# A change to a kernel

A Trainium2 kernel in Tile. Each change is traced through the code before it is run; then its result is given, and at the end why.

## The inputs

From the reference program:

~~~python
D_MODEL = 1024
BATCH = 1
SEQ = 512
DEPTH = 1
CHUNK = 64
Q_BLOCK = 128
SB_HEADS = 8
SB_HEAD_DIM = 64
SB_WIDTH = SB_HEADS * SB_HEAD_DIM
HG_HEADS = 4
HG_HEAD_DIM = 128
HG_WIDTH = HG_HEADS * HG_HEAD_DIM
N_BRANCH = 2
D_FF = 4 * D_MODEL
IN_COLS = 3 * SB_WIDTH + 4 * HG_WIDTH + N_BRANCH * D_MODEL
EPS = 1e-6
DEPTH_2 = 2
GRID_W = 64
CTX_LEN = 256
N_MIXERS = 2
N_A = (DEPTH_2 + 1) // 2
N_B = DEPTH_2 // 2
MLA_HEADS = 8
QK_NOPE = 128
QK_ROPE = 64
V_DIM = 128
QK_DIM = QK_NOPE + QK_ROPE
Q_LORA = 384
KV_LORA = 256
ROPE_THETA = 10000.0
GM_CHUNK = 128
GM_GROUPS = 8
GM_HALF = 2 * D_MODEL
GM_GROUP_DIM = GM_HALF // GM_GROUPS
FFN_HIDDEN = 4 * D_MODEL
N_MOD = 6
_drawn_inputs = setup_inputs
def setup_inputs(seed=0):
    out = dict(first_inputs(seed))
    for name, value in second_inputs(seed + 1).items():
        if name != "x":
            out[name + "_2"] = value
    return out
def setup_inputs(seed=0):
    import zlib
    import numpy as np
    out = dict(_drawn_inputs(seed))
    spreads = {}
    factors = {'b_gate': 6.064,
     'lb_logits': 2.766,
     'hg_norm_g': 3.349,
     'ctx_2': 4.913,
     'norm_mix_g_2': 3.259,
     'mla_q_a_norm_2': 8.0,
     'mla_kv_a_norm_2': 8.0,
     'mla_q_norm_2': 8.0,
     'mla_k_norm_2': 8.0,
     'gm_ln_g_2': 5.454,
     'gm_ln_b_2': 24.207,
     'gm_bs_2': 5.698,
     'norm_ffn_g_2': 4.561}
    for name, (base, spread) in spreads.items():
        noise = np.random.default_rng([zlib.crc32(name.encode()), seed]).standard_normal(out[name].shape)
        drawn = base * np.exp(spread * noise) if base else spread * noise
        out[name] = __import__('jax').numpy.asarray(drawn.astype(out[name].dtype))
    for name, factor in factors.items():
        out[name] = (out[name] * factor).astype(out[name].dtype)
    return out
~~~

## The kernel

This version passes the check below. Parts that the changes do not touch are left out, as marked.

~~~python
from contextlib import ExitStack, contextmanager
import numpy as np
import concourse.bass as bass
import concourse.tile as tile
from concourse import mybir
F32 = mybir.dt.float32
F32R = mybir.dt.float32r
BF16 = mybir.dt.bfloat16
U8 = mybir.dt.uint8
U32 = mybir.dt.uint32
I32 = mybir.dt.int32
AF = mybir.ActivationFunctionType
ALU = mybir.AluOpType
AX = mybir.AxisListType
PSUM = bass.MemoryType.PSUM
T = 512
TC = 256
EPS = 1e-6
ORDER = """
H0f0 S0f1 S0f2 S0f0 S0a S0z0 S0t0 S0z1 S0z2 S0t1 S0t2 S0z3 S0z4 S0t3 S0v0 H0f1 H0f2 S0t4 H0f3 S1f2 H0a H0c S1f1
S0z5 S0z6 H0b H0d H0e H0l7 H0l4 H0l1 S1f0 H0l5 H0l2 S0t5 S0t6 H0l0 H0l6 H0l3 S0z7 H0o H0p H0r S0t7 S0v1 S1a S1z0
S1t0 S1z1 S1t1 S1z2 S1t2 S1z3 S1t3 S1z4 S1z5 S1v0 S1t4 S1t5 H2f2 S1z6 S1z7 S2f0 S1t6 S2f1 S1t7 S2f2 S1v1 S2a
S2z0 S2t0 S3f1 S2z1 H1f1 S2z2 S2z3 S2t1 S2t2 S2t3 H1f0 S2z4 S2z5 S2v0 S2t4 S2t5 S2z6 S3f0 S2z7 H3f3 S2t6 H1f2
S2t7 H1f3 H1a H1c S2v1 H1b H1d H1e H1l7 S3f2 S3a H1l3 H2f3 S3z0 H1l2 S3t0 S3z1 H1l4 H1l6 S3z2 H3f0 H1l0 S3t1
S3t2 S3z3 S3t3 S3z4 S3v0 H1l5 S3z5 S3t4 H1l1 S3t5 S3z6 S3t6 H2f1 H1o H1p B4 S3z7 S3t7 H2f0 H2a H1r H2c H2b H2d
H2e H2l7 H2l4 S3v1 H3f2 A0 B5 H2l6 G0 H2l1 A1 H3f1 G1 H2l5 H3a H2l0 H2l3 H2l2 H3c H3b H3d H3e H3l3 H3l2 H3l7 A2
H3l1 H3l0 G2 H3l4 A3 H3l6 G3 H3l5 H3o A6 H2o A4 H2p G4 H3p H2r A5 G5 G6 B0 H3r M0 B7 A7 G7 B1 B3 M1 B2 M2 M3 M4
B6 M5 M6 M7
"""
TAGS = dict(sb=6, hg=16, gate=7)
LATER = (15, 32, 14, 26, 7, 26, 8, 29, 8, 40, 10, 31, 14, 40, 5, 29)
ADA = ((2, 2, 3, 4, 5, 6, 8, 8, 9, 9, 10, 11, 12, 13, 14, 15, 18, 19, 20, 21, 22, 23, 25, 26, 27, 28, 29, 30, 31, 32, 33, 34, 36, 37, 38, 39, 40, 41, 42, 43, 44, 45, 46, 47, 48, 50, 51, 51), (9, 11, 13, 15, 17, 19, 21, 23, 25, 27, 29, 31, 33, 35, 37, 39, 41, 43, 45, 47, 49, 51, 53, 55))
WARM = 9
FAST = (True, True)
MIXED = ("m0 m1 m2 p0 m3 p1 m4 p2 m5 p3 m6 m7", "m0 m1 p0 m2 p1 m3 m4 p2 m5 p3 m6 m7")
HALF = (slice(0, TC), slice(TC, T))
LEVELS = (64, 32, 16, 8, 4, 2, 1)
COLS = (
    ("g1", 8), ("bg", 16), ("lba", 4), ("lbb", 4), ("hgg", 4), ("g2", 8), ("gf", 8),
    ("ab0", 48), ("ab1", 48), ("nm0", 8), ("nm1", 8), ("nf0", 8), ("nf1", 8),
    ("qan", 3), ("kvan", 2), ("qnn", 1), ("qnp", 1), ("knn", 1), ("knp", 1), ("lng", 16), ("lnb", 16),
)
COL = {}
# ... lines 44 to 47 left out
NCOL = _at
def cut(rs, c):
    return [(h[:, c], l[:, c]) for h, l in rs]
BANKS = dict(k="P", K="PO", q="P", Q="P", v="PO", t="O", a="O", w="P")
BEGIN = "a0 a1 z0 k0 k1 a2 k2 z2 q0 q1 z1 q2 n0 q3 v0 n1 Q2 Q0 K0 v1 K2 v2"
UNITS = ("s0 t0 s1 m0 v0* t1 v1* m1 v2* v3* p0 t2 v4* v5* K1* Q1* p1 o0 o1 o2 p2 o3",
         "t0 s0 k0 s1 t1 m0 m1 k1 t2 p0 p1 o4 k2 o5 p2",
         "s0 s1 t0 t1 n0 q0 m0 t2 q1 m1 p0 p1 p2 q2 q3",
         "t0 s0 s1 m0 m1 Q2 t1 Q0 w0 p0 K0 t2 K2 w1 p1 p2 n1 w2")
MAN = ""
TAIL = "t0 t1 t2 p0 p1 p2 w3"
ENG = dict(scale="P", kr="DP", kp="DP", pt="D", v="D", k="D", cos="P")
CTX = (20, 22, 25, 26, 27, 28, 30)
class Kernel:
    def __init__(self, ctx, tc, aps, tap=None):
        self.ctx, self.tc, self.nc, self.a = ctx, tc, tc.nc, aps
        self.tap = tap or (lambda *x: None)
    def S(self, n=T, dt=F32, name="t"):
        return self.sp.tile([128, n], dt, tag="s", name=name)
    def H(self, name="t"):
        return self.hp.tile([128, TC], F32, tag="h", name=name)
    def F(self, n=T, dt=F32, name="f", tag="f"):
        return self.fp.tile([128, n], dt, tag=tag, name=name, bufs=self.tags.get(tag))
    def P(self, name="ps"):
        return self.pp.tile([128, 512], F32, tag="ps", name=name)
    def O(self, name="po"):
        return self.pp.tile([128, 512], F32, tag="po", name=name)
    def Q(self, name="pq", tag="pq"):
        return self.pq.tile([128, 512], F32, tag=tag, name=name, bufs=self.banks[tag])
    @contextmanager
    def phase(self, name, banks, **tags):
        tc = self.tc
        with tc.tile_pool(name=f"f{name}", bufs=1, reuse_waits="tile") as self.fp, ExitStack() as es:
            self.tags, self.banks = tags, banks
            self.pq = es.enter_context(tc.tile_pool(name=f"q{name}", bufs=1, space=PSUM, reuse_waits="tile"))
            yield
    def col(self, name, i=0):
        c = COL[name] + i
        return self.cols[:, c:c + 1]
    def tt(self, out, a, b, op, eng=None):
        return (eng or self.nc.vector).tensor_tensor(out=out, in0=a, in1=b, op=op)
    def stt(self, out, a, s, b, op0, op1, eng=None):
        (eng or self.nc.vector).scalar_tensor_tensor(out=out, in0=a, scalar=s, in1=b, op0=op0, op1=op1)
    def act(self, out, x, func, scale=1.0, bias=0.0, **k):
        self.nc.scalar.activation(out=out, in_=x, func=func, scale=scale, bias=bias, **k)
    def split_into(self, hi, lo, x, gain=None, eng=None):
        nc = self.nc
        if gain is None:
            nc.scalar.copy(hi, x)
            self.tt(lo, x, hi.bitcast(F32), ALU.subtract, eng)
        else:
            self.act(hi, x, AF.Copy, scale=gain)
            self.stt(lo, x, gain, hi.bitcast(F32), ALU.mult, ALU.subtract)
    def split(self, x, gain=None, n=T, tag=None, eng=None):
        if tag is None:
            hi, lo = self.S(n, F32R, "hi"), self.S(n, F32R, "lo")
        else:
            hi, lo = self.F(n, F32R, "hi", tag), self.F(n, F32R, "lo", tag)
        self.split_into(hi, lo, x, gain, eng)
        return hi, lo
    def wraw(self, src):
        n = src.shape[-1]
        raw = self.wp.tile([128, 1024], F32, tag="wr", name="wr")[:, :n]
        self.last_load = self.nc.sync.dma_start(raw, src)
        return raw
    def wload(self, src):
        n = src.shape[-1]
        raw = self.wraw(src)
        hi = self.wp.tile([128, 1024], F32R, tag="wh", name="wh")[:, :n]
        lo = self.wp.tile([128, 1024], F32R, tag="wl", name="wl")[:, :n]
        self.split_into(hi, lo, raw)
        return hi, lo
    def wkeep(self, src, wide=False):
        raw, out = self.wraw(src), []
        if wide:
            return self.wsplit(self.split(raw, n=1024, tag="big"), 8)
        for i in range(2):
            w = self.split(raw[:, 512 * i:512 * i + 512], tag="f")
            out += self.wsplit(w, 4)
        return out
    def wsplit(self, w, k, c=128):
        hi, lo = w
        return [(hi[:, i * c:(i + 1) * c], lo[:, i * c:(i + 1) * c]) for i in range(k)]
    def mm3(self, out, ls, rs, start=True, stop=True, **k):
        n = len(ls)
        for i, ((lh, ll), (rh, rl)) in enumerate(zip(ls, rs)):
            for j, (l, r) in enumerate(((lh, rh), (lh, rl), (ll, rh))):
                self.nc.tensor.matmul(out, l, r, start=start and i == j == 0, stop=stop and i == n - 1 and j == 2, **k)
                self.tick(out.shape[-1])
    def region(self):
        self.due, self.open = [], self.tc.manual_schedule(engines={mybir.EngineType.PE})
        self.open.__enter__()
    def region_end(self):
        while self.due:
            self.due.pop(0)[1]()
        self.open.__exit__(None, None, None)
        self.due = self.open = None
    def later(self, n, f):
        self.due.append([n, f])
    def tick(self, n):
        if self.due:
            for d in self.due:
                d[0] -= n / 256
            for d in [d for d in self.due if d[0] <= 0]:
                self.due.remove(d)
                d[1]()
    def soon(self):
        return self.tc.high_priority(offset=400)
    def mm(self, out, l, r, start=True, stop=True):
        self.nc.tensor.matmul(out, l, r, start=start, stop=stop)
    def recip(self, out, x):
        self.nc.vector.reciprocal(out=out, in_=x)
    class Sum:
        def __init__(self, k, n=T, gains=None):
            self.k, self.n, self.gains, self.acc = k, n, gains, []
        def add(self, x, m=None):
# ... lines 164 to 176 left out
        def half(self, x, z, m):
            k, g = self.k, self.gains
            sq = k.H("sq")
            k.act(sq, x[:, HALF[z]], AF.Square)
            a = [y[:, HALF[z]] for y in self.acc]
            k.tt(a[0], a[0], sq, ALU.add)
            if g is not None:
                k.stt(a[1], sq, g[:, m, 1:2], a[1], ALU.mult, ALU.add)
        def collect(self, out, z):
            k, n = self.k, len(self.acc)
            for i, x in enumerate(self.acc):
                for t in range(2):
                    c = slice(TC * z + 128 * t, TC * z + 128 * t + 128)
                    r = k.ones[:, 0:2] if n == 1 else k.sel[:, 2 * i:2 * i + 2]
                    k.mm(out[:, 2 * t:2 * t + 2], x[:, c], r, i == t == 0, i == n - 1 and t == 1)
    def small(self, n=8, dt=F32, name="c"):
        return self.cp.tile([128, 16], dt, tag="c", name=name)[:, :n]
    def sums(self, acc, n=T, bank=None):
        ps = (bank or self.P)()
        for t in range(n // 128):
            self.mm(ps[:, 2 * t:2 * t + 2], acc[:, 128 * t:128 * t + 128], self.ones[:, 0:2])
        return ps[:, :n // 64]
    def rsqrt(self, out, x, d):
        v = self.nc.vector
        a = self.small(16, name="ra")[:, :x.shape[1]]
        v.tensor_scalar(out=a, in0=x, scalar1=1.0 / d, scalar2=EPS, op0=ALU.mult, op1=ALU.add)
        self.newton(out, a)
    def newton(self, out, a):
        b = self.small(16, name="rb")[:, :a.shape[1]]
        self.nc.vector.tensor_scalar(out=out.bitcast(I32), in0=a.bitcast(I32), scalar1=-0.5, scalar2=1597463007.0,
                                     op0=ALU.mult, op1=ALU.add)
        for _ in range(3):
            self.tt(b, out, out, ALU.mult)
            self.stt(b, b, -0.5, a, ALU.mult, ALU.mult)
            self.stt(out, b, 1.5, out, ALU.add, ALU.mult)
    def diag(self, c, n=T, i=0):
        k = n // 128
        d = self.S(n, name="diag")
        return d, self.tt(d.rearrange("p (k c) -> p k c", c=128), self.ident[:, None, :].to_broadcast([128, k, 128]),
                          c.rearrange("p (k two) -> p k two", two=2)[:, :, i:i + 1].to_broadcast([128, k, 128]), ALU.mult)
    def spread_diag(self, d, bank=None):
        ps, n = (bank or self.P)(), d.shape[-1]
        self.mm(ps[:, :n], self.ones, d)
        return ps[:, :n]
    def spread(self, c, n=T, bank=None, i=0):
        return self.spread_diag(self.diag(c, n, i)[0], bank)
    def rstd(self, acc, d, n=T, bank=None):
        c = self.small()[:, :n // 64]
        self.rsqrt(c, self.sums(acc, n, bank), d)
        return self.spread(c, n, bank)
    def mod_gain(self, norm, m, which):
        o = self.kp.tile([128, 8], F32, tag=f"mg{self.uid}", name="mg")
        self.uid += 1
        sc = m[:, 8 * which:8 * which + 8]
        c = COL[norm]
        self.stt(o, sc, 1.0, self.cols[:, c:c + 8], ALU.add, ALU.mult)
        return o
    def first(self, ps, ws, xs):
        for c in HALF:
            todo = [(i, x, p, w) for i, x in enumerate(cut(xs, c)) for p, w in zip(ps, ws)]
            for i, x, p, w in sorted(todo, key=lambda t: ps.index(t[2])) if c is HALF[1] else todo:
                self.mm3(p[:, c], w[i:i + 1], [x], i == 0, i == len(xs) - 1)
        self.region_end()
    def down(self, srcs, rs, bank, residual, sums, done, whole=4, begun={}, wide=False):
        for m in range(whole):
            ps = begun[m][0] if m in begun else bank()
# ... lines 243 to 265 left out
                def norm(z=z, cols=cols, when=when):
                    with self.soon():
                        sums.collect(cols, z)
                        then = done(z, cols)
                        def spread():
                            with self.soon():
                                r = self.spread(then[0], TC, self.P, then[2])
                            then[1](r)
                        self.later(when[2 * z + 1], spread)
                self.later(when[2 * z], norm)
    def renorm(self, norm, m, which):
        state = []
        def done(z, cols):
            if not state:
                self.xs = [(self.S(T, F32R, "hl"), self.S(T, F32R, "hl")) for _ in range(8)]
                state.append(self.mod_gain(norm, m, which + 1))
            c = self.small()[:, :4]
            self.rsqrt(c, cols[:, :4], 1024)
            return (c, lambda r: self.modulate(self.xs, self.x, r, state[0], m[:, 8 * which:8 * which + 8], HALF[z]), 0)
        return done
    def modulate(self, out, xs, r, gains, shifts, c):
        for k in range(8):
            t = self.H("mod")
            self.stt(t, xs[k][:, c], gains[:, k:k + 1], r, ALU.mult, ALU.mult)
            hi, lo = (x[:, c] for x in out[k])
            if k % 2:
                self.act(t, t, AF.Identity, bias=shifts[:, k:k + 1])
                self.nc.scalar.copy(hi, t)
                self.tt(lo, t, hi.bitcast(F32), ALU.subtract, self.nc.gpsimd)
            else:
                self.act(hi, t, AF.Identity, bias=shifts[:, k:k + 1])
                self.stt(lo, t, shifts[:, k:k + 1], hi.bitcast(F32), ALU.add, ALU.subtract)
    def context(self):
        nc, a, mc = self.nc, self.a, self.m[2]
        cx, sc = [], self.Sum(self, TC)
# ... lines 301 to 307 left out
        xc = [(self.F(TC, F32R, "hl", "xc"), self.F(TC, F32R, "hl", "xc")) for _ in range(8)]
        self.modulate(xc, cx, r, self.mod_gain("nm0", mc, 1), mc[:, 0:8], slice(0, TC))
        yield
        hi, lo, pe = self.S(T, F32R, "ckv"), self.S(T, F32R, "ckv"), self.S(name="pe")
        raw, ss = [], self.Sum(self, TC)
        for i in range(2):
            ps = self.P()[:, :TC]
            self.mm3(ps, self.wsplit(self.wload(a["wkv_a"][i]), 8), xc)
            ss.add(ps)
            t = self.H("ckv")
            self.act(t, ps, AF.Copy, scale=self.col("kvan", i))
            raw.append(t)
            yield
        ps = self.P()[:, :TC]
        self.mm3(ps, self.wsplit(self.wload(a["wkv_a"][2]), 8), xc)
        self.act(pe[:, TC:], ps, AF.Square)
        self.act(pe[:, :TC], ps, AF.Copy, scale=self.col("knp"))
        yield
        r = self.rstd(ss.acc[0], 256, TC)
        c = []
        for i in range(2):
            self.tt(raw[i], raw[i], r, ALU.mult)
            self.split_into(hi[:, HALF[i]], lo[:, HALF[i]], raw[i])
            c.append((hi[:, HALF[i]], lo[:, HALF[i]]))
        self.ctx_kv = c, pe[:, :TC], pe[:, TC:]
    def ada_begin(self):
        nc, a = self.nc, self.a
        self.sc = []
        for i in range(2):
            t = self.F(1024, F32, "silu", "silu")
            nc.sync.dma_start(t, a["cc"][i:i + 1, :].to_broadcast([128, 1024]))
            for j in range(2):
# ... lines 340 to 344 left out
        self.silu = self.dp.tile([1, 1024], F32, tag="silu", name="silu")
        nc.sync.dma_start(self.silu, self.sc[0][0:1, :])
    def ada_again(self):
        self.sc = [self.F(1024, F32, "silu", "silu")]
        self.nc.sync.dma_start(self.sc[0], self.silu.to_broadcast([128, 1024]))
    def ada(self, layer, lo, hi):
        nc = self.nc
        for n in range(lo, hi):
            w = self.wp.tile([128, 1024], F32, tag="wr", name="ada")
# ... lines 354 to 359 left out
                d = self.F(1024, BF16, "adaj", "adaj")
                nc.vector.scalar_tensor_tensor(out=d, in0=w, scalar=1.0, in1=s, op0=ALU.mult, op1=ALU.mult,
                                               accum_out=m[:, n:n + 1])
        c = COL[f"ab{layer}"]
        for m in ([self.m[0]] if layer == 0 else [self.m[1]]):
            self.tt(m[:, lo:hi], m[:, lo:hi], self.cols[:, c + lo:c + hi], ALU.add)
        if layer == 0 and lo < 16:
            h = min(hi, 16)
            self.tt(self.m[2][:, lo:h], self.m[2][:, lo:h], self.cols[:, c + lo:c + h], ALU.add)
    def block_sums(self, xs, eng=None):
        B = [[] for _ in range(7)]
        a0, a1 = HALF
        add, sub = ALU.add, ALU.subtract
        def step(k):
            x, y = (self.S(name="bx") for _ in range(2))
            for z, (h, l) in ((x, xs[k]), (y, xs[k + 4])):
                self.tt(z, h.bitcast(F32), l.bitcast(F32), add, eng)
            out = [(self.F(TC, F32R, "bh", "cb"), self.F(TC, F32R, "bl", "cb")) for _ in range(3)]
            out.append(tuple(z[:, a1] for z in xs[k]))
            t, u = (self.S(name="bt") for _ in range(2))
            t1, t2, t3, t4 = t[:, a0], t[:, a1], u[:, a0], u[:, a1]
            for i, (d, p, q) in enumerate(((t1, x[:, a1], x[:, a0]), (t2, y[:, a1], t1), (t3, y[:, a1], x[:, a1]))):
                self.tt(d, p, q, sub, eng)
                self.split_into(*out[i], d)
            self.tt(t4, y[:, a0], t2, sub, eng)
            for i, b in enumerate((tuple(z[:, a0] for z in xs[k]), tuple(z[:, a0] for z in xs[k + 4]),
                                   tuple(z[:, a1] for z in xs[k + 4]), out[3], *out[:3])):
                B[i].append(b)
            return lambda: self.split_into(*out[3], t4)
        return B, step
    def seven(self, w, w_next, B, eng):
        nc = self.nc
        r0, r1 = self.wraw(w), self.wraw(w_next)
        lo, hi = slice(0, 512), slice(512, 1024)
        a11, a12, a21, a22 = r0[:, lo], r0[:, hi], r1[:, lo], r1[:, hi]
        add, sub = ALU.add, ALU.subtract
        a0, a1 = HALF
        s3, s1, s2, s4 = (self.S(name="ws") for _ in range(4))
        def pair(*parts):
            h, l = (self.wp.tile([128, 1024], F32R, tag=t, name=t) for t in ("wh", "wl"))
            for i, p in enumerate(parts):
                c = slice(512 * i, 512 * i + 512)
                self.split_into(h[:, c], l[:, c], p)
            return [self.wsplit((h[:, 512 * i:512 * i + 512], l[:, 512 * i:512 * i + 512]), 4) for i in range(len(parts))]
        self.tt(s3, a11, a21, sub, eng)
        self.tt(s1, a21, a22, add, eng)
        self.tt(s2, s1, a11, sub, eng)
        self.tt(s4, a12, s2, sub, eng)
        y, x = self.O(), self.P()
        w11, w3 = pair(a11, s3)
        w1, w2 = pair(s1, s2)
        w12, w22 = pair(a12, a22)
        w4, = pair(s4)
        p, s, v = self.H("p1"), self.S(name="p57"), self.H("u2")
        u = [self.S(name="u") for _ in range(2)]
        k = dict(skip_group_check=True)
        self.mm3(x[:, a0], w11, B[0], True, True)
        nc.scalar.copy(p, x[:, a0])
        self.mm3(y[:, a1], w3, B[6], True, False)
        self.mm3(y[:, a0], w1, B[4], False, True)
        nc.scalar.copy(s, y)
        self.mm3(x[:, a1], w2, B[5], False, True, **k)
        self.tt(v, x[:, a1], p, add)
        self.tt(u[1][:, a1], s[:, a0], s[:, a1], add)
        self.tt(u[1][:, a1], u[1][:, a1], v, add)
        self.mm3(x[:, a0], w12, B[1], False, True, **k)
        nc.scalar.copy(u[0][:, a0], x[:, a0])
        self.mm3(y[:, a1], w22, B[3], False, False, **k)
        self.tt(u[1][:, a0], y[:, a1], v, add)
        self.mm3(y[:, a0], w4, B[2], False, True, **k)
        self.tt(u[0][:, a1], y[:, a0], v, add)
        return u
    def mlp(self, w1, w2, xs, residual, scale=None, extra=None, down=None, begin=None, fast=None):
        step = [0]
        count, start = begin or (3, lambda ps, ws: self.first(ps, ws, xs))
        def tick():
            if extra:
                extra(step[0])
                step[0] += 1
        def ff1(g, between=None):
            r = []
            for j in range(8):
                if g == j == 0:
                    begun = [self.Q() for _ in range(count)]
                    start(begun, [self.wsplit(self.wload(w1[i]), 8) for i in range(count)])
                if g == 0 and j < count:
                    ps = begun[j]
                else:
                    w = self.wload(w1[g * 8 + j])
                    ps = self.O() if j % 2 else self.P()
                    self.mm3(ps, self.wsplit(w, 8), xs)
                t = self.F(name="relu", tag="relu")
                if scale is None:
                    self.nc.vector.tensor_scalar(out=t, in0=ps, scalar1=0.0, scalar2=None, op0=ALU.max)
                else:
                    self.stt(t, ps, 0.0, scale, ALU.max, ALU.mult)
                self.act(t, t, AF.Square)
                r.append(self.split(t, tag="f"))
                if between:
                    between(j)
                tick()
            return r
        def ff2(g, acts, tiles=range(8)):
            if g == 3 and down:
                self.down([[w2[g * 8 + m]] for m in range(8)], acts, self.Q, residual, *down)
                return
            for m in tiles:
                w = self.wload(w2[g * 8 + m])
                ps = self.Q()
                self.mm3(ps, self.wsplit(w, 8), acts)
                x = residual(m, ps, slice(0, T))
                if g == 3:
                    self.nc.sync.dma_start(self.a["out"][m], x)
                tick()
        def ff1_fast(g, j, r):
            u = self.seven(w1[g * 8 + j], w1[g * 8 + j + 4], B, fast)
            for i in (1, 0):
                self.stt(u[i], u[i], 0.0, u[i], ALU.max, ALU.mult)
                r[j + 4 * i] = self.split(u[i], tag="f")
                tick()
        if fast:
            B, sums = self.block_sums(xs)
            late = []
            acts = ff1(0, lambda j: late.append(sums(j - 3)) if 3 <= j < 7 else None)
            for f in late:
                f()
            for g in range(3):
                nx = [None] * 8
                for what in (MIXED[0] if g == 0 else MIXED[1]).split():
                    i = int(what[1])
                    if what[0] == "p":
                        ff1_fast(g + 1, i, nx)
                    else:
                        ff2(g, acts, (i,))
                acts = nx
            ff2(3, acts)
            return
        acts = ff1(0)
        for g in range(4):
            nx = ff1(g + 1) if g < 3 else None
            ff2(g, acts)
            acts = nx
    def run(self):
        nc, tc, ctx, a = self.nc, self.tc, self.ctx, self.a
        self.uid, self.edge, self.due = 0, 0, None
        self.kp = kp = ctx.enter_context(tc.tile_pool(name="const", bufs=1))
        self.wp = ctx.enter_context(tc.tile_pool(name="w", bufs=3))
        self.sp = ctx.enter_context(tc.tile_pool(name="s", bufs=30))
        self.cp = ctx.enter_context(tc.tile_pool(name="c", bufs=12))
        self.dp = ctx.enter_context(tc.tile_pool(name="d", bufs=1, space=bass.MemoryType.DRAM))
        self.pp = ctx.enter_context(tc.tile_pool(name="ps", bufs=2, space=PSUM))
        self.cols = kp.tile([128, NCOL], F32, tag="cols", name="cols")
        self.ones = kp.tile([128, 128], F32, tag="ones", name="ones")
        nc.vector.memset(self.ones, 1.0)
        self.eps = kp.tile([128, 1], F32, tag="eps", name="eps")
        nc.vector.memset(self.eps, EPS)
        self.ident = kp.tile([128, 128], F32, tag="ident", name="ident")
        self.sel = kp.tile([128, 8], F32, tag="sel", name="sel")
        self.m = m0, m1, mc = [kp.tile([128, 48], F32, tag=f"m{i}", name="m") for i in range(3)]
        with self.phase("a", dict(wT=3, o=1), xs=16, qv=8, hm=2, rs=1, lb=1, **TAGS):
            self.mixer_one()
        self.hp = ctx.enter_context(tc.tile_pool(name="h", bufs=6))
        with self.phase("b", dict(pq=4), f=32, relu=2, silu=2, adaj=1, cx=8, xc=16):
            self.mlp_one()
        with self.phase("c", dict(pl=2, pc=1, o=1), cs=2, pe0=1, kd=1, ckv0=4, v=13, qpe=4, qn=5, k=16, pt=4,
                        pr=4, sm=6, rq=2):
            self.mla(m0, mc)
        with self.phase("d", dict(pq=4), f=32, relu=3, cb=24, silu=1, adaj=1):
            self.mla_out(m0)
            self.tap("x2", self.x)
            self.modulated_mlp(0, m0)
        self.tap("x3", self.x)
        with self.phase("e", dict(pq=4), f=40, big=3, st=4, mv=1, b=2, silu=1, adaj=1):
            self.gmlp(m1)
        self.tap("x4", self.x)
        with self.phase("f", dict(pq=4), f=32, relu=4, cb=24):
            self.modulated_mlp(1, m1)
    def mlp_one(self):
        nc, a, h = self.nc, self.a, self.x
        xs, r2 = self.xs, self.S(name="rstd")
        self.tap("h", h)
        def norm():
            c = self.small()
            with self.soon():
                self.rsqrt(c, self.sums(self.ss.acc[0], T, self.O), 1024)
                d = self.diag(c)
                self.norm_end = d[1].ins
            def spread():
                with self.soon():
                    nc.scalar.copy(r2, self.spread_diag(d[0], self.O))
            self.later(44, spread)
        def start(ps, ws):
            self.region()
            self.later(26, norm)
            for k in range(8):
                for p, w in zip(ps, ws):
                    self.mm3(p, w[k:k + 1], xs[k:k + 1], k == 0, k == 7)
            self.region_end()
        self.ada_begin()
        g2 = self.kp.tile([128, 16], F32, tag="g2", name="g2").rearrange("p (k two) -> p k two", two=2)
        nc.vector.memset(g2[:, :, 0:1], 1.0)
        gf = self.cols[:, COL["gf"]:COL["gf"] + 8].unsqueeze(2)
        self.tt(g2[:, :, 1:2], gf, gf, ALU.mult)
        m0 = self.m[0]
        def residual(m, ps, c):
            self.tt(h[m][:, c], h[m][:, c], ps, ALU.add)
            return h[m]
        ctx = self.context()
        def extra(i):
            for n in range(48):
                if ADA[0][n] == i:
                    with self.tc.issue_after(self.norm_end):
                        self.ada(0, n, n + 1)
            if i in CTX:
                next(ctx, None)
        self.c1 = self.kp.tile([128, 8], F32, tag="c1", name="c1")
        gs = self.kp.tile([128, 8], F32, tag="gh", name="gh")
        def done(z, cols):
            if z == 0:
                self.xs = [(self.S(T, F32R, "hl"), self.S(T, F32R, "hl")) for _ in range(8)]
                self.tt(gs, self.mod_gain("nm0", m0, 1), self.cols[:, COL["gf"]:COL["gf"] + 8], ALU.mult)
            a, e, v = self.small(4), self.small(4), self.nc.vector
            v.tensor_scalar(out=a, in0=cols[:, :4], scalar1=1.0 / 1024, scalar2=None, op0=ALU.mult)
            a1, a2 = (a.rearrange("p (t two) -> p t two", two=2)[:, :, i:i + 1] for i in range(2))
            v.tensor_scalar(out=a1, in0=a1, scalar1=EPS, scalar2=None, op0=ALU.add)
            self.stt(a2, a1, EPS, a2, ALU.mult, ALU.add)
            self.newton(e, a)
            v.tensor_copy(out=self.c1[:, 4 * z:4 * z + 4], in_=e)
            return e, lambda r: self.modulate(self.xs, h, r, gs, m0[:, 0:8], HALF[z]), 1
        self.h = h
        self.mlp(a["ff1"], a["ff2"], xs, residual, r2, extra, (self.Sum(self, gains=g2), done), begin=(2, start))
        self.tap("h2", h)
    def mixer_one(self):
        nc, tc, a = self.nc, self.tc, self.a
        xs, ssq, ws = [], self.Sum(self), {}
        parts = {}
        for m in (0, 4, 8):
            parts[m] = [self.wp.tile([128, 1024], d, tag=t, name=t) for t, d in (("wr", F32), ("wh", F32R), ("wl", F32R))]
            ws[m] = parts[m][1:]
        x = [self.S(name="x") for _ in range(8)]
        with tc.manual_schedule(engines={mybir.EngineType.SP}):
            nc.sync.dma_start(self.cols, a["cols"])
            for k in range(8):
                c = slice(128 * k, 128 * k + 256)
                nc.sync.dma_start(x[k], a["xT"][k])
                for m, (raw, _, _) in parts.items() if k % 2 == 0 else ():
                    nc.sync.dma_start(raw[:, c], a["w_in"][m][:, c])
            nc.sync.dma_start(self.ident, a["ident"])
        ps = self.O()
        for _ in range(WARM):
            self.mm(ps[:, :128], self.ones, self.ones)
        for k in range(8):
            c = slice(128 * k, 128 * k + 256)
            for raw, hi, lo in parts.values() if k % 2 == 0 else ():
                self.split_into(hi[:, c], lo[:, c], raw[:, c])
            xs.append(self.split(x[k], self.col("g1", k), tag="xs"))
            ssq.add(x[k])
        nc.sync.dma_start(self.sel, a["sel"])
        pre = {m: self.Q("pre", "wT") for m in ws}
        for k in range(8):
            for m, w in ws.items():
                self.mm3(pre[m], self.wsplit(w, 8)[k:k + 1], xs[k:k + 1], k == 0, k == 7)
        state = {}
        def norm():
            if not state:
                state["r"] = self.S(name="rstd")
                nc.scalar.copy(state["r"], self.rstd(ssq.acc[0], 1024, bank=self.O))
            return state["r"]
        def feat(m, name="u", tag="f"):
            ps = pre.pop(m, None)
            if ps is None:
                w = self.wload(a["w_in"][m])
                ps = self.P()
                self.mm3(ps, self.wsplit(w, 8), xs)
            t = self.F(name=name, tag=tag)
            self.tt(t, ps, norm(), ALU.mult)
            return t
# ... lines 637 to 645 left out
        for p in range(4):
            self.sb_pair(p, do, feat, qz, vz, osb)
            self.hgrn(p, do, feat, ohg)
        gates, part = {}, {}
        def gate(b, m):
            t = gates[b, m] = feat(28 + 8 * b + m, "gate", "gate")
            self.act(t, t, AF.Sigmoid, bias=self.col("bg", 8 * b + m))
# ... lines 653 to 670 left out
        for what in ORDER.split():
            do[what]()
        self.x, self.xs, self.ss = [], [], self.Sum(self)
# ... lines 674 to 719 left out
        def turn(h, i):
            if i == 0:
                bank = [self.Q("wT", "wT") for _ in range(3)]
                s["wT"] = [bank[0], bank[1], bank[2], bank[1][:, 384:]]
            b = s["b", h, i]
            for j in range(i + 1):
                nc.tensor.transpose(s["wT"][j][:, 128 * (i - j):128 * (i - j) + 128], b[:, 128 * j:128 * j + 128],
                                    self.ident)
# ... lines 728 to 743 left out
        def qkv(i):
            s[i] = feat(4 * i + p, "qkv", "sb")
# ... lines 746 to 767 left out
        small = self.F(16, name="small", tag="lb")
        lb, oml, mx, eb = (small[:, 4 * i:4 * i + 4] for i in range(4))
        ca, cb = (self.cols[:, COL[n]:COL[n] + 4] for n in ("lba", "lbb"))
# ... lines 771 to 780 left out
    def hgrn(self, h, do, feat, out):
        nc, lb, oml, masks, reset, s = self.nc, self.lb, self.oml, self.masks, self.reset, {}
        C3 = lambda x: x.rearrange("p (c t) -> p c t", t=128)
        def fiqg(i):
            s[i] = feat(12 + 4 * i + h, "fiqg", "hg")
# ... lines 786 to 817 left out
        def edges():
            q, k, b = s[2], s["k"], s["b"]
            eb = self.F(name="eb", tag="hg")
            self.act(eb, b, AF.Exp)
            qe = self.F(name="qe", tag="hg")
            self.tt(qe, q, eb, ALU.mult)
            d = self.F(name="d", tag="hg")
            b3 = C3(b)
            self.tt(C3(d), b3[:, :, 127:128].to_broadcast([128, 4, 128]), b3, ALU.subtract)
            self.act(d, d, AF.Exp)
            self.tt(d, d, k, ALU.mult)
            s.update(eb=eb, qe=qe, d=d)
        def turn():
            d = s["d"]
            kt = self.O("kt")
            for j in range(3):
                nc.tensor.transpose(kt[:, 128 * j:128 * j + 128], d[:, 128 * j:128 * j + 128], self.ident)
            kd = self.F(name="kd", tag="hg")
            nc.scalar.copy(kd[:, :384], kt[:, :384])
            s["kd"] = kd
# ... lines 838 to 850 left out
        def level(l):
            q, k, b, sT = s[2], s["k"], s["b"], s["sT"]
            ps = self.O("sc")
            if l < 7:
                w = LEVELS[l]
                x = self.F(name="x", tag="hg")
                B = lambda y: y.rearrange("p (c t) -> p c t", t=2 * w)
# ... lines 858 to 884 left out
        def norm():
            c = s["c"] = self.small()
            self.rsqrt(c, self.sums(s["ss"], T, self.O), 128)
        def gated():
            oo = s["oo"]
            self.tt(oo, oo, self.spread(s["c"], T, self.O), ALU.mult)
            self.tt(oo, oo, s[3], ALU.mult)
            self.tap(f"ohg{h}", [oo])
            out[h] = oo
# ... lines 894 to 898 left out
        for l in range(8):
            do[f"{n}l{l}"] = lambda l=l: level(l)
    def residual(self, m, ps, gate, c):
        self.stt(self.x[m][:, c], ps, gate, self.x[m][:, c], ALU.mult, ALU.add)
        return self.x[m]
    def modulated_mlp(self, layer, m):
        nc, a = self.nc, self.a
        xs = self.xs
        if layer == 0:
            self.ada_again()
        def residual(i, ps, c):
            return self.residual(i, ps, m[:, 40 + i:41 + i], c)
        def extra(i):
            for n in range(len(ADA[1])):
                if layer == 0 and ADA[1][n] == i:
                    self.ada(1, n, n + 1)
        self.mlp(a["f1"][layer], a["f2"][layer], xs, residual, None, extra,
                 (self.Sum(self), self.renorm("nm1", self.m[1], 0)) if layer == 0 else None, fast=FAST[layer] and nc.vector)
    def mla(self, m, mc):
        nc, a = self.nc, self.a
        xs = self.xs
        self.saved = self.dp.tile([8, 128, T], F32, tag="saved", name="saved")
# ... lines 921 to 926 left out
        def bank(kind):
            b = BANKS[kind]
            used["b" + kind] = n = used.get("b" + kind, -1) + 1
            return dict(P=self.P, O=self.O)[b[n % len(b)]]()
        def eng(kind):
            e = ENG[kind]
            used[kind] = n = used.get(kind, -1) + 1
            return dict(P=nc.gpsimd, D=nc.vector)[e[n % len(e)]]
        def rope(x):
            s = self.S(name="rot")
            nc.vector.stream_shuffle(s, x, swap)
            self.tt(s, s, sin, ALU.mult, nc.gpsimd)
            self.tt(x, x, cos, ALU.mult, eng("cos"))
            self.tt(x, x, s, ALU.add)
# ... lines 941 to 948 left out
        NS = (T, TC)
# ... lines 950 to 957 left out
        rk, rk2, spe = (self.kp.tile([128, 12], F32, tag=n, name=n) for n in ("rk", "rk2", "spe"))
        rcq = self.kp.tile([128, 8], F32, tag="rcq", name="rcq")
        rb = rcq.rearrange("p (t two) -> p t two", two=2)[:, :, 0:1].to_broadcast([128, 4, 2])
        cq, sqq = [], self.Sum(self)
        def latent(i):
            ps = bank("a")
            self.mm3(ps, self.wsplit(self.wload(a["wq_a"][i]), 8), xs)
            sqq.add(ps)
            cq.append(self.split(ps, self.col("qan", i)))
            if i == 2:
                xs.clear()
        def query_settle():
            self.rsqrt(rcq, self.sums(sqq.acc[0], T), 384)
        kd = self.F(768, name="kd", tag="kd")
        def settle():
            nc.vector.memset(rk, 1.0)
            self.rsqrt(rk[:, :8], self.sums(ss.acc[0], T), 256)
            self.tt(rk2, rk, rk, ALU.mult)
            ps = self.P()
            for t in range(6):
                x = pe2[:, 128 * t:128 * t + 128] if t < 4 else self.ctx_kv[2][:, 128 * (t - 4):128 * (t - 4) + 128]
                self.mm(ps[:, 2 * t:2 * t + 2], x, sel[:, 6:8])
            nc.vector.tensor_copy(out=spe, in_=ps[:, :12])
            rope(pe)
        def turn_rot():
            for z in range(2):
                ps = self.O(name="pT")[:, :NS[z]]
                for t in range(NS[z] // 128):
                    nc.tensor.transpose(ps[:, 128 * t:128 * t + 128], kv[z][1][:, 128 * t:128 * t + 128], self.ident)
                nc.scalar.copy(kd[:, T * z:T * z + NS[z]], ps)
        self.o = []
        H = lambda x: x.rearrange("p (h c) -> p h c", h=2)
        B = lambda x: x.rearrange("p (j c) -> p j c", c=128)
# ... lines 991 to 1027 left out
        def key_turn(w, i):
            w.k[i] = []
            for src, gain in ((w.kr, self.col("knn")), (w.kp, None)):
                ps = bank("K")
                for j in range(4):
                    n = 2 * j + i if i < 2 else 2 * (4 + j % 2) + j // 2
                    nc.tensor.transpose(ps[:, 128 * j:128 * j + 128], B(src[n // 4])[:, n % 4], self.ident)
                w.k[i].append(self.split(ps, gain, tag="k", eng=None if gain is not None else eng("k")))
        def queries(w, t):
            if t == 0:
                w.wq = [self.wload(a["wq"][w.p][:, :768]), self.wload(a["wq"][w.p][:, 768:])]
                w.qr = [self.S(name="qr") for _ in range(3)]
            ps = bank("q")[:, :384]
            tt = slice(128 * t, 128 * t + 128)
            for k in range(3):
                g, s = w.wq[k // 2], slice(384 * (k % 2), 384 * (k % 2) + 384)
                self.mm3(ps, [(cq[k][0][:, tt], cq[k][1][:, tt])], [(g[0][:, s], g[1][:, s])], k == 0, k == 2)
            nc.scalar.copy(w.qr[t // 2][:, 256 * (t % 2):256 * (t % 2) + 256], ps[:, :256])
            nc.scalar.copy(w.qr[2][:, tt], ps[:, 256:])
# ... lines 1047 to 1096 left out
            def __init__(u, w, h, half):
                u.w, u.h, u.half = w, h, half
                u.probs = []
            def scores(u, i):
                w, h = u.w, u.h
                t = 2 * u.half + i
                tt = slice(128 * t, 128 * t + 128)
                if i == 0:
                    u.pc, u.pl = self.Q("pc", "pc"), []
                ps = self.Q("pl", "pl")
                u.pl.append(ps)
                q, qpe = [x[:, tt] for x in w.qn[h]], w.qpe[h][:, tt]
                for out, k, r in ((ps, *w.k[h]), (H(u.pc)[:, i], *[[H(y)[:, h] for y in x] for x in w.k[2]])):
                    for j, (x, y) in enumerate(((q[0], k[0]), (q[0], k[1]), (q[1], k[0]), (qpe, r[0]), (qpe, r[1]))):
                        self.mm(out, x, y, j == 0, j == 4)
# ... lines 1112 to 1125 left out
                eng("scale").tensor_scalar(out=e, in0=e, scalar1=sm[:, 3:4], scalar2=None, op0=ALU.mult)
                u.probs.append(e)
            def turn(u, j):
                if j == 0:
                    u.pt = []
                ps = bank("t")
                for b in range(2):
                    for i in range(2):
                        at = 256 * b + 128 * i
                        nc.tensor.transpose(ps[:, at:at + 128],
                                            u.probs[i][:, 128 * (2 * j + b):128 * (2 * j + b) + 128], self.ident)
                u.pt.append(self.split(ps, tag="pt", eng=eng("pt")))
# ... lines 1138 to 1157 left out
        def early_split(i):
            os.append(self.split(self.o[i]))
        def early(i):
            m, g = divmod(i, 2)
            if g == 0:
                self.begun[m] = bank("w"), self.wsplit(self.wload(a["wo"][m]), 8)
            ps, w = self.begun[m]
            self.mm3(ps, w[3 * g:3 * g + 3], os[3 * g:3 * g + 3], g == 0, False)
# ... lines 1166 to 1183 left out
        begin, units = BEGIN.split(), [x.split() for x in UNITS]
# ... lines 1185 to 1208 left out
    def gmlp(self, m):
        nc, a = self.nc, self.a
        xs = self.xs
        ws = self.F(1024, name="ws", tag="big")
# ... lines 1213 to 1255 left out
        for c in range(16):
# ... lines 1257 to 1276 left out
            um.append(self.split(u, tag="f"))
        def residual(i, ps, c):
            for _ in range(min(2, len(todo))):
                self.ada(1, todo[0], todo.pop(0) + 1)
            return self.residual(i, ps, m[:, 16 + i:17 + i], c)
        self.down([[a["gw_o"][i, g] for g in range(2)] for i in range(8)], um, self.Q, residual, self.Sum(self),
                  self.renorm("nf1", m, 3), 6, wide=True)
def _stat(w):
    k, m = w.shape
    return w.reshape(k // 128, 128, m // 128, 128).transpose(2, 1, 0, 3).reshape(m // 128, 128, k)
def _mov(w):
    k, n = w.shape
    return w.reshape(k // 256, 2, 128, n // 512, 512).transpose(3, 0, 2, 1, 4).reshape(n // 512, k // 256, 128, 1024)
def _down(w):
    return w.reshape(4, 8, 128, 8, 128).transpose(0, 3, 2, 1, 4).reshape(32, 128, 1024)
def _rope():
    half = 32
    inv = (np.float32(10000.0) ** (-np.arange(0, half, 2, dtype=np.float32) / np.float32(half))).astype(np.float32)
    row = np.repeat(np.arange(T // 64, dtype=np.float32), 64)
    col = np.tile(np.arange(64, dtype=np.float32), T // 64)
    ar, ac = row[:, None] * inv, col[:, None] * inv
    ang = np.concatenate([ar, ar, ac, ac], axis=1)
    sign = np.where((np.arange(64) // 16) % 2 == 0, -1.0, 1.0).astype(np.float32)
    return np.tile(np.cos(ang).T, (2, 1)), np.tile((np.sin(ang) * sign).T, (2, 1))
def layout(i):
# ... lines 1302 to 1328 left out
    vec = dict(g1=i["norm1_g"][0], bg=i["b_gate"][0], lba=lb[0], lbb=lb[1], hgg=i["hg_norm_g"][0],
# ... lines 1330 to 1332 left out
               qnn=qn[:128], qnp=np.tile(qn[128:], 2), knn=kn[:128], knp=np.tile(kn[128:], 2),
# ... lines 1334 to 1344 left out
def kernel(**inputs):
# ... lines 1346 to 1349 left out
    aps = {n[3:]: nc.dram_tensor(n, x.shape, mybir.dt.from_np(x.dtype), kind="ExternalInput").ap()
           for n, x in arrays.items()}
    aps["out"] = nc.dram_tensor("out_T", (8, 128, T), F32, kind="ExternalOutput").ap()
# ... lines 1353 to 1358 left out
~~~

## The check

Each version is built for the chip and then run in the instruction-level simulator with its race detector on. The run must end, and the outputs must be finite and agree with the reference within bounds. A version can fail by a data race, a semaphore race, a deadlock, NaN or inf, wrong values, a read of memory that it has not written, or a refusal by the build. The simulator fills memory that was never written with NaN and refuses most reads of bytes that still belong to an earlier tile. Tile gives a tile its slot at its first write; tiles of one tag take their slots in the order in which the code first writes them, while other ready work may be reordered; a deadlock over slots is found when the kernel is built. The race detector takes semaphore waits and drains, with what follows from them, as order. Queue order serves between TensorE's matmuls and transposes, except in the row-tile case below; on another engine it does not order a compute instruction's write after an earlier compute instruction's read, whatever the distance. It also counts as data races, when nothing orders them, two engines on one PSUM bank and 32-partition quadrant, reads included; two matmuls from different row tiles of one tiling mode into one bank and quadrant; and two Pool instructions in which different Q7 cores both read or both write the same 16 partitions, the cores being counted from each operand's start partition. A wait on an engine's compute instruction covers its earlier compute instructions. Most reads of SBUF or PSUM bytes last written under another tensor's name are refused, padding included.

## Change 1, to the kernel above

~~~diff
--- before.py
+++ after.py
@@ -29,7 +29,7 @@
 """
 TAGS = dict(sb=6, hg=16, gate=7)
 LATER = (15, 32, 14, 26, 7, 26, 8, 29, 8, 40, 10, 31, 14, 40, 5, 29)
-ADA = ((2, 2, 3, 4, 5, 6, 8, 8, 9, 9, 10, 11, 12, 13, 14, 15, 18, 19, 20, 21, 22, 23, 25, 26, 27, 28, 29, 30, 31, 32, 33, 34, 36, 37, 38, 39, 40, 41, 42, 43, 44, 45, 46, 47, 48, 50, 51, 51), (9, 11, 13, 15, 17, 19, 21, 23, 25, 27, 29, 31, 33, 35, 37, 39, 41, 43, 45, 47, 49, 51, 53, 55))
+ADA = ((2, 2, 3, 3, 4, 5, 6, 7, 8, 8, 9, 10, 11, 12, 13, 14, 25, 26, 27, 28, 29, 30, 31, 32, 33, 34, 35, 36, 37, 38, 39, 40, 41, 42, 43, 44, 45, 46, 47, 48, 49, 50, 51, 52, 53, 54, 55, 56), (9, 11, 13, 15, 17, 19, 21, 23, 25, 27, 29, 31, 33, 35, 37, 39, 41, 43, 45, 47, 49, 51, 53, 55))
 WARM = 9
 FAST = (True, True)
 MIXED = ("m0 m1 m2 p0 m3 p1 m4 p2 m5 p3 m6 m7", "m0 m1 p0 m2 p1 m3 m4 p2 m5 p3 m6 m7")
@@ -57,7 +57,7 @@
 MAN = ""
 TAIL = "t0 t1 t2 p0 p1 p2 w3"
 ENG = dict(scale="P", kr="DP", kp="DP", pt="D", v="D", k="D", cos="P")
-CTX = (20, 22, 25, 26, 27, 28, 30)
+CTX = (8, 15, 16, 17, 18, 19, 20)
 class Kernel:
     def __init__(self, ctx, tc, aps, tap=None):
         self.ctx, self.tc, self.nc, self.a = ctx, tc, tc.nc, aps
@@ -366,7 +366,7 @@
         if layer == 0 and lo < 16:
             h = min(hi, 16)
             self.tt(self.m[2][:, lo:h], self.m[2][:, lo:h], self.cols[:, c + lo:c + h], ALU.add)
-    def block_sums(self, xs, eng=None):
+    def block_sums(self, xs, eng=None, tags=None):
         B = [[] for _ in range(7)]
         a0, a1 = HALF
         add, sub = ALU.add, ALU.subtract
@@ -374,9 +374,9 @@
             x, y = (self.S(name="bx") for _ in range(2))
             for z, (h, l) in ((x, xs[k]), (y, xs[k + 4])):
                 self.tt(z, h.bitcast(F32), l.bitcast(F32), add, eng)
-            out = [(self.F(TC, F32R, "bh", "cb"), self.F(TC, F32R, "bl", "cb")) for _ in range(3)]
+            out = [tuple(self.F(TC, F32R, "b", next(tags) if tags else "cb") for _ in range(2)) for _ in range(3)]
             out.append(tuple(z[:, a1] for z in xs[k]))
-            t, u = (self.S(name="bt") for _ in range(2))
+            t, u = self.two(tags, "bt")
             t1, t2, t3, t4 = t[:, a0], t[:, a1], u[:, a0], u[:, a1]
             for i, (d, p, q) in enumerate(((t1, x[:, a1], x[:, a0]), (t2, y[:, a1], t1), (t3, y[:, a1], x[:, a1]))):
                 self.tt(d, p, q, sub, eng)
@@ -387,31 +387,41 @@
                 B[i].append(b)
             return lambda: self.split_into(*out[3], t4)
         return B, step
-    def seven(self, w, w_next, B, eng):
+    def two(self, small, name):
+        if not small:
+            return [self.S(name=name) for _ in range(2)]
+        t = self.F(1024, name=name, tag="silu")
+        return t[:, :512], t[:, 512:]
+    def seven(self, w, w_next, B, eng, small=None):
         nc = self.nc
         r0, r1 = self.wraw(w), self.wraw(w_next)
         lo, hi = slice(0, 512), slice(512, 1024)
         a11, a12, a21, a22 = r0[:, lo], r0[:, hi], r1[:, lo], r1[:, hi]
         add, sub = ALU.add, ALU.subtract
         a0, a1 = HALF
-        s3, s1, s2, s4 = (self.S(name="ws") for _ in range(4))
-        def pair(*parts):
-            h, l = (self.wp.tile([128, 1024], F32R, tag=t, name=t) for t in ("wh", "wl"))
-            for i, p in enumerate(parts):
-                c = slice(512 * i, 512 * i + 512)
-                self.split_into(h[:, c], l[:, c], p)
-            return [self.wsplit((h[:, 512 * i:512 * i + 512], l[:, 512 * i:512 * i + 512]), 4) for i in range(len(parts))]
+        s3, s1 = self.two(small, "ws")
+        s2, s4 = (s3, s1) if small else self.two(small, "ws")
+        def pair():
+            return [self.wp.tile([128, 1024], F32R, tag=t, name=t) for t in ("wh", "wl")]
+        def part(hl, i, p):
+            c = slice(512 * i, 512 * i + 512)
+            self.split_into(hl[0][:, c], hl[1][:, c], p)
+            return self.wsplit((hl[0][:, c], hl[1][:, c]), 4)
         self.tt(s3, a11, a21, sub, eng)
         self.tt(s1, a21, a22, add, eng)
+        hl = pair()
+        w11, w3 = part(hl, 0, a11), part(hl, 1, s3)
         self.tt(s2, s1, a11, sub, eng)
+        hl = pair()
+        w1 = part(hl, 0, s1)
         self.tt(s4, a12, s2, sub, eng)
+        w2 = part(hl, 1, s2)
+        hl = pair()
+        w12, w22 = part(hl, 0, a12), part(hl, 1, a22)
+        w4 = part(pair(), 0, s4)
         y, x = self.O(), self.P()
-        w11, w3 = pair(a11, s3)
-        w1, w2 = pair(s1, s2)
-        w12, w22 = pair(a12, a22)
-        w4, = pair(s4)
         p, s, v = self.H("p1"), self.S(name="p57"), self.H("u2")
-        u = [self.S(name="u") for _ in range(2)]
+        u = [self.F(name="u", tag="relu") if small else self.S(name="u") for _ in range(2)]
         k = dict(skip_group_check=True)
         self.mm3(x[:, a0], w11, B[0], True, True)
         nc.scalar.copy(p, x[:, a0])
@@ -429,7 +439,7 @@
         self.mm3(y[:, a0], w4, B[2], False, True, **k)
         self.tt(u[0][:, a1], y[:, a0], v, add)
         return u
-    def mlp(self, w1, w2, xs, residual, scale=None, extra=None, down=None, begin=None, fast=None):
+    def mlp(self, w1, w2, xs, residual, scale=None, extra=None, down=None, begin=None, fast=None, plain=1, tags=None):
         step = [0]
         count, start = begin or (3, lambda ps, ws: self.first(ps, ws, xs))
         def tick():
@@ -472,20 +482,31 @@
                     self.nc.sync.dma_start(self.a["out"][m], x)
                 tick()
         def ff1_fast(g, j, r):
-            u = self.seven(w1[g * 8 + j], w1[g * 8 + j + 4], B, fast)
+            u = self.seven(w1[g * 8 + j], w1[g * 8 + j + 4], B, fast, tags)
             for i in (1, 0):
-                self.stt(u[i], u[i], 0.0, u[i], ALU.max, ALU.mult)
+                self.stt(u[i], u[i], 0.0, u[i] if scale is None else scale, ALU.max, ALU.mult)
+                if scale is not None:
+                    self.act(u[i], u[i], AF.Square)
                 r[j + 4 * i] = self.split(u[i], tag="f")
                 tick()
         if fast:
-            B, sums = self.block_sums(xs)
+            B, sums = self.block_sums(xs, tags=tags)
             late = []
-            acts = ff1(0, lambda j: late.append(sums(j - 3)) if 3 <= j < 7 else None)
+            if plain == 1:
+                acts = ff1(0, lambda j: late.append(sums(j - 3)) if 3 <= j < 7 else None)
+            else:
+                acts = ff1(0)
+                nx = ff1(1)
+                for m in range(8):
+                    ff2(0, acts, (m,))
+                    if m >= 4:
+                        late.append(sums(m - 4))
+                acts = nx
             for f in late:
                 f()
-            for g in range(3):
+            for g in range(plain - 1, 3):
                 nx = [None] * 8
-                for what in (MIXED[0] if g == 0 else MIXED[1]).split():
+                for what in (MIXED[0] if g == plain - 1 else MIXED[1]).split():
                     i = int(what[1])
                     if what[0] == "p":
                         ff1_fast(g + 1, i, nx)
@@ -587,7 +608,8 @@
             v.tensor_copy(out=self.c1[:, 4 * z:4 * z + 4], in_=e)
             return e, lambda r: self.modulate(self.xs, h, r, gs, m0[:, 0:8], HALF[z]), 1
         self.h = h
-        self.mlp(a["ff1"], a["ff2"], xs, residual, r2, extra, (self.Sum(self, gains=g2), done), begin=(2, start))
+        self.mlp(a["ff1"], a["ff2"], xs, residual, r2, extra, (self.Sum(self, gains=g2), done), (2, start),
+                 nc.vector, 2, iter(["cx"] * 8 + ["xc"] * 16))
         self.tap("h2", h)
     def mixer_one(self):
         nc, tc, a = self.nc, self.tc, self.a
~~~

### Trace

**Step 1. Hunks in order.**
- `ADA[0]`: the step at which each of 48 modulation columns of layer 0 is computed.
- `CTX`: the seven steps of the context generator move from 20..30 to 8..20.
- `block_sums`: takes `tags`; six `[128, 256]` F32R tiles per step come from a named tag, and `t, u` from `two`.
- `two`: with `small`, halves of one `[128, 1024]` tile of tag `silu`.
- `seven`: `s2, s4` alias `s3, s1` when small; the splits are interleaved; `u` comes from tag `relu`.
- `mlp`: gains `plain` and `tags`; `ff1_fast` handles `scale`; a second opening path runs when `plain` is 2.
- `mlp_one`: passes `nc.vector`, 2 and 24 tag names.

**Step 2. The tag iterator.** Does it run out? Each `block_sums` step takes 3 × 2 = 6 names; `sums(0)` to `sums(3)` take 24, and the list is 8 + 16 = 24. Elsewhere the iterator serves only as a truth value. Phase b has `cx=8, xc=16`, so each slot is taken once by these tiles.

**Step 3. Are the `cx` and `xc` slots free by then?** Ticks 0..7 are `ff1(0)`, 8..15 are `ff1(1)`, and 16..23 are `ff2(0)`. `sums(0)` follows tick 20. `CTX` ends at 20, and the last `xc` reader printed is the third `wkv_a` product, one `next` before the end. `modulate` reads `cx` earlier still. Part of `context` is left out, but seven `next` calls cover the five printed sections and leave two for hidden ones. The new tiles follow all these readers.

**Step 4. Does the context have its modulation columns?** It needs `mc[:, 0:16]`. Entries n = 0..15 of `ADA[0]` are 2, 2, 3, 3, 4, 5, 6, 7, 8, 8, 9, 10, 11, 12, 13, 14. All are written by tick 14. The section that calls `modulate` comes at tick 16 if two yields are hidden, and `extra` runs `ada` before `next(ctx, None)`. The order holds.

**Step 5. `silu` slots.** `bufs` is 2, and `ada_begin` fills both with `self.sc`. `sc[0]` is still needed by later columns. Part of `ada` is left out; the printed `lo < 16` condition for `self.m[2]` indicates that the context half ends with n = 15, at tick 14, which would free one slot. Every `two` tile then passes through that slot.

Can `sums(1)` get it? Tile 0's half `t4` is read by `late[0]`, which the code issues after `sums(3)`. `late[0]` needs `t4`, and the earlier readers of `xs[0][:, a1]` must be done: the matmuls of `ff1(0)` and `ff1(1)`, and the add in `sums(0)`. None of these waits for tile 1. As other ready work may be reordered, `late[0]` can run and release tile 0. No cycle shows.

**Step 6. Aliases in `seven`.** The order is: s3 = a11−a21, s1 = a21+a22; split a11 and s3; s2 = s1−a11 overwrites s3 after its split; split s1; s4 = a12−s2 overwrites s1 after its split; split s2; split a12 and a22; split s4. Each value is used before it is overwritten, and Tile tracks these reuses. The four `wh`/`wl` pairs share 3 slots. The fourth waits on the matmuls with `w11` and `w3`, which need only the first pair and `B`.

**Step 7. `relu`, `f` and the arithmetic.** The two `u` tiles fill `relu=2` and are released after their splits. `f=32` holds 16 + 16: `acts` and `nx` during `ff1(1)`, then `ff2(0)` drains the first 16. `stt(u, u, 0.0, scale, max, mult)` followed by `Square` equals the plain `ff1` formula; all operands are SBUF F32 on VectorE. PSUM still uses `O`, `P` and four `pq` banks.

**Step 8. Does every entry of `ADA[0]` meet a tick?** `extra(i)` calls `ada(0, n, n + 1)` only where `ADA[0][n] == i`, and `i` starts at 0. The ticks are:
- `ff1(0)`: 8, steps 0..7.
- `ff1(1)`: 8, steps 8..15.
- `ff2(0)`: 8, steps 16..23.
- g = 1 in `range(plain - 1, 3)`: four `p`, two ticks each, and eight `m`: 16, steps 24..39.
- g = 2: 16 more, steps 40..55.
- `ff2(3)`: `if g == 3 and down:` calls `self.down(...)` and returns before any `tick()`.

The total is 56, so the last step is 55. The passing code also has 8 + 3 × 16 = 56 ticks; its `ADA[0]` ends at 51 and `ADA[1]` at 55, in agreement with that bound.

The new list has 16 entries up to 14, then 25..56, which is 32 entries: 48 in all. n = 46 falls on 55. n = 47 falls on 56, which never comes.

**Step 9. Is column 47 written elsewhere?** `down` is partly left out, but its signature receives no `extra`, and the `residual` of `mlp_one` only adds `ps` to `h[m]`. `self.tick` in `mm3` serves the `due` list and is a different function. `modulated_mlp(0, m0)` calls `self.ada(1, ...)`, and the visible `gmlp` residual does too; both fill `m[1]`. The bias add `self.tt(m[:, lo:hi], ...)` sits inside the same `ada` call, so it is missed as well. `self.m` is allocated with `kp.tile([128, 48], ...)` with no memset printed; hidden lines of `ada_begin` are not guessed at.

**Step 10. Who reads column 47?** In `modulated_mlp(0, m0)`, `residual` passes `m[:, 40 + i:41 + i]` as a scalar. For i = 7 this is `m0[:, 47:48]`, in `self.stt(self.x[m][:, c], ps, gate, ...)`. The first `ff2` pass, with m = 7, performs it on every schedule. Nothing printed wrote those four bytes per partition; `kp` is the first pool opened, so no earlier tile printed lies there. The memory is unwritten and filled with NaN.

**Step 11. Weighing.** The slot chain through `silu` is tight but shows no cycle. The fault that is certain is the lost last column: the schedule runs to step 56 while the ticks stop at 55. The forecast is that the read of the never-written `m0[:, 47]` in the first feed-forward residual of layer 0 fails the run; a hidden memset would turn it into wrong values.

Verdict before the run: it reads memory that it has not written, or goes out of bounds (chance of passing: 5 in 100).

### Result

The version read memory that it had not written, or went out of bounds.

~~~text
RuntimeError: Attempt to read data for sbuf tensor m_79 (id: 11) accessed memory that's uninitialized
~~~

## Trying a fix

Steps 8 to 10 found this: the message names tile m_79, which fits `m0`, whose column 47 waits for step 56 while ticks end at 55. The repair must supply a step that occurs; 55 keeps the new schedule, and `ADA[1]` already stops there.

~~~diff
--- before.py
+++ after.py
@@ -30,5 +30,5 @@
 TAGS = dict(sb=6, hg=16, gate=7)
 LATER = (15, 32, 14, 26, 7, 26, 8, 29, 8, 40, 10, 31, 14, 40, 5, 29)
-ADA = ((2, 2, 3, 3, 4, 5, 6, 7, 8, 8, 9, 10, 11, 12, 13, 14, 25, 26, 27, 28, 29, 30, 31, 32, 33, 34, 35, 36, 37, 38, 39, 40, 41, 42, 43, 44, 45, 46, 47, 48, 49, 50, 51, 52, 53, 54, 55, 56), (9, 11, 13, 15, 17, 19, 21, 23, 25, 27, 29, 31, 33, 35, 37, 39, 41, 43, 45, 47, 49, 51, 53, 55))
+ADA = ((2, 2, 3, 3, 4, 5, 6, 7, 8, 8, 9, 10, 11, 12, 13, 14, 25, 26, 27, 28, 29, 30, 31, 32, 33, 34, 35, 36, 37, 38, 39, 40, 41, 42, 43, 44, 45, 46, 47, 48, 49, 50, 51, 52, 53, 54, 55, 55), (9, 11, 13, 15, 17, 19, 21, 23, 25, 27, 29, 31, 33, 35, 37, 39, 41, 43, 45, 47, 49, 51, 53, 55))
 WARM = 9
 FAST = (True, True)
~~~

Step 55 now computes columns 46 and 47, so all 48 columns of `m0` are written before the layer 0 feed-forward reads `m0[:, 47:48]`. Two columns at one step already occur at 2, 3 and 8, and no tile is added. The failing run had already been built, so a slot deadlock is unlikely. What remains is a later race or wrong value that the stopped run did not reach. Chance of passing: 88 in 100.

The patched version passed the check.

The run confirms the cure on this check: with 47 moved to step 55, `m0` is filled before its gates are read and nothing later fails. No line of the change is undone: only the last entry of `ADA[0]` moves, and two columns now share the last step. The words "no tile is added" above are wrong: `ada(0, 47, 48)` never ran in the failing version, and now it takes at least one more tile `w` of tag `wr`; no tag or slot is added. `extra` in `mlp_one` would still silently skip a step that never comes; a check there is another place to mend. The patched version was not run on a chip.

## Why change 1 failed

The deciding rule comes from the code: `extra(i)` computes a column only where `ADA[0][n] == i`, so an entry that no tick reaches is skipped silently. Before the change the list ended at 51, inside the same count of ticks. A chip would be harmed too: the gate for `x[7]` is never computed there either, and whatever those SBUF bytes held would be used.

The trace in hindsight. Steps 8 and 10 decided it and hold: the first counted the ticks, the second found the reader.

Step 5 rested on left-out lines of `ada` for when a `silu` slot becomes free, and steps 3 and 4 on left-out lines of `context`, where two hidden sections were assumed. The failing version was built and ran, so no slot deadlock stopped the build. The patched version, with only the list altered, passes, so the `silu` chain, the aliases in `seven` and the reused `cx` and `xc` tiles hold there.

Steps 9 and 11 left open a hidden memset of `m0`; the refused read, together with the pass after only that entry moved, shows that none covered column 47.

To carry over. When a change edits a table of step numbers that trigger work by equality, or the loop that advances the step, count the steps actually reached, early returns included, and check that every table entry whose work is needed names one of them.
